# A change to a kernel

A Trainium2 kernel in Tile. Each change is traced through the code before it is run; then its result is given, and at the end why.

## The inputs

From the reference program:

~~~python
D_MODEL = 1024
BATCH = 1
SEQ = 1024
DEPTH = 1
CTX_LEN = 256
GRID_W = 64
GLA_HEADS = 4
GLA_DK = 128
GLA_DV = 256
GLA_KW = GLA_HEADS * GLA_DK
GLA_VW = GLA_HEADS * GLA_DV
GATE_RANK = 16
GATE_NORM = 16.0
CHUNK = 64
ROPE_BASE = 10000.0
POOL_WINDOWS = (2, 4, 8, 16)
POOL_GROUPS = 4
POOL_W = D_MODEL
POOL_GW = POOL_W // POOL_GROUPS
EPS = 1e-6
IN_SPLITS = (GLA_KW, GLA_KW, GLA_VW, GLA_VW, GATE_RANK, GATE_RANK, POOL_W, POOL_W, D_MODEL, D_MODEL)
D_IN = 2 * GLA_KW + 2 * GLA_VW + 2 * GATE_RANK + 2 * POOL_W + 2 * D_MODEL
kernel_name = "hybrid_gla_pool_prefix_dit"
_drawn_inputs = setup_inputs
def setup_inputs(seed: int = 0) -> dict:
    key = jax.random.key(seed)
    ks = jax.random.split(key, 24)
    f32 = jnp.float32
    nrm = lambda k, s, sc: jax.random.normal(k, s, f32) * sc
    return {
        "x": nrm(ks[0], (BATCH, SEQ, D_MODEL), 1.0),
        "c": nrm(ks[1], (BATCH, D_MODEL), 1.0),
        "ctx": nrm(ks[2], (BATCH, CTX_LEN, D_MODEL), 1.0),
        "c_ctx": nrm(ks[3], (D_MODEL,), 1.0),
        "w_mod": nrm(ks[4], (DEPTH, D_MODEL, 3 * D_MODEL), D_MODEL ** -0.5),
        "b_mod": nrm(ks[5], (DEPTH, 3 * D_MODEL), 0.01),
        "norm_g": 1.0 + nrm(ks[6], (DEPTH, D_MODEL), 0.1),
        "w_in": nrm(ks[7], (DEPTH, D_MODEL, D_IN), D_MODEL ** -0.5),
        "w_gate_up_f": nrm(ks[8], (DEPTH, GATE_RANK, GLA_KW), GATE_RANK ** -0.5),
        "b_gate_f": jax.random.uniform(ks[9], (DEPTH, GLA_KW), f32, 1.0, 5.0),
        "w_gate_up_b": nrm(ks[10], (DEPTH, GATE_RANK, GLA_KW), GATE_RANK ** -0.5),
        "b_gate_b": jax.random.uniform(ks[11], (DEPTH, GLA_KW), f32, 1.0, 5.0),
        "gla_norm_g": 1.0 + nrm(ks[12], (DEPTH, GLA_DV), 0.1),
        "w_pool": nrm(ks[13], (DEPTH, POOL_GROUPS, POOL_GW, POOL_GW), POOL_GW ** -0.5),
        "pool_scale": 1.0 + nrm(ks[14], (DEPTH, POOL_W), 0.1),
        "w_branch_a": nrm(ks[15], (DEPTH, GLA_VW, D_MODEL), GLA_VW ** -0.5),
        "w_branch_b": nrm(ks[16], (DEPTH, POOL_W, D_MODEL), POOL_W ** -0.5),
        "w_out": nrm(ks[17], (DEPTH, D_MODEL, D_MODEL), D_MODEL ** -0.5),
        "final_norm_g": 1.0 + nrm(ks[18], (D_MODEL,), 0.1),
    }
def setup_inputs(seed=0):
    import zlib
    import numpy as np
    out = dict(_drawn_inputs(seed))
    spreads = {}
    factors = {'b_mod': 4.914}
    for name, (base, spread) in spreads.items():
        noise = np.random.default_rng([zlib.crc32(name.encode()), seed]).standard_normal(out[name].shape)
        drawn = base * np.exp(spread * noise) if base else spread * noise
        out[name] = __import__('jax').numpy.asarray(drawn.astype(out[name].dtype))
    for name, factor in factors.items():
        out[name] = (out[name] * factor).astype(out[name].dtype)
    return out
~~~

## The kernel

This version passes the check below. Parts that the changes do not touch are left out, as marked.

~~~python
from contextlib import ExitStack
import numpy as np
import concourse.bass as bass
import concourse.tile as tile
from concourse import mybir
from concourse._compat import with_exitstack
F32 = mybir.dt.float32
F32R = mybir.dt.float32r
U8 = mybir.dt.uint8
AF = mybir.ActivationFunctionType
ALU = mybir.AluOpType
P = 128
D = 1024
KT = D // P
L = 1024
LC = 256
NH = 4
HALF = 512
CPH = HALF // P
INV_NORM = 1.0 / 16.0
EPS = 1e-6
LEVELS = (64, 32, 16, 8, 4, 2, 1)
WINDOWS = (2, 4, 8, 16)
PAD = 8
O_Q, O_K, O_V, O_ZA, O_LR, O_UB, O_ZB, O_GA, O_GB = 0, 512, 1024, 2048, 3072, 3104, 4128, 5152, 6176
R_C, R_CC, R_BSH, R_BSC, R_NG, R_PS, R_BF, R_BB, R_GG, N_ROWS = 0, 8, 16, 24, 32, 40, 48, 52, 56, 58
C_ID, C_ONE, C_M, C_CNT, N_CONST = 0, 128, 256, 258, 284
BUFS = dict(h=32, wr=2, wh=4, wl=4, z=2, t8=1, lr=4, s2=8, sw=2, v=8, qk=8, bx=2, A=2, kt=2, S=6, S0=4, on=1,
            tb=4, dec=4, r2=4)
BANKS = dict(pj=3, sc=2, o=1, st=1, tr=1)
@with_exitstack
def hybrid_kernel(ctx: ExitStack, tc: tile.TileContext, x, ctx_in, rows, w_mod, b_gate_row,
                  w_in, w_up_f, w_up_b, w_pool, w_a, w_b, w_out, fin_g, consts, masks, rope, out):
    nc = tc.nc
    sb = ctx.enter_context(tc.tile_pool(name="sb", bufs=1))
    ps = ctx.enter_context(tc.tile_pool(name="ps", bufs=1, space=bass.MemoryType.PSUM))
    dr = ctx.enter_context(tc.tile_pool(name="dr", bufs=1, space=bass.MemoryType.DRAM))
    n_tiles = [0]
    def T(tag, shape, dt=F32):
        n_tiles[0] += 1
        return sb.tile(shape, dt, name=f"{tag}_{n_tiles[0]}", tag=tag, bufs=BUFS[tag])
    def PT(tag):
        n_tiles[0] += 1
        return ps.tile([P, HALF], F32, name=f"p{tag}_{n_tiles[0]}", tag=tag, bufs=BANKS[tag])
    def const(name, shape, dt=F32):
        return sb.tile(shape, dt, name=name)
    def act(out, in_, func=AF.Copy, **kw):
        return nc.scalar.activation(out, in_, func, **kw)
    def tt(out, a, b, op):
        return nc.vector.tensor_tensor(out=out, in0=a, in1=b, op=op)
    def ts(out, a, s1, op0, s2=None, op1=None):
        if op1 is None:
            return nc.vector.tensor_scalar(out=out, in0=a, scalar1=s1, scalar2=None, op0=op0)
        return nc.vector.tensor_scalar(out=out, in0=a, scalar1=s1, scalar2=s2, op0=op0, op1=op1)
    def stt(out, a, s, b, op0, op1):
        return nc.vector.scalar_tensor_tensor(out=out, in0=a, scalar=s, in1=b, op0=op0, op1=op1)
    def mm(out, lhsT, rhs, start, stop):
        return nc.tensor.matmul(out, lhsT=lhsT, rhs=rhs, start=start, stop=stop)
    def load(out, in_):
        return nc.sync.dma_start(out=out, in_=in_)
    def split(hi, lo, src):
        act(hi, src)
        tt(lo, src, hi.bitcast(F32), ALU.subtract)
    def chunks(ap, n=P):
        return ap.rearrange("p (c n) -> p c n", n=n)
    cst = const("cst", [P, N_CONST])
    load(cst, consts)
    ident = cst[:, C_ID:C_ID + P]
    ones = cst[:, C_ONE:C_ONE + P]
    m_lo = cst[:, C_M:C_M + 1]
    m_sgn = cst[:, C_M + 1:C_M + 2]
    rows_sb = T("on", [N_ROWS, P])
    load(rows_sb, rows)
    cols = const("cols", [P, N_ROWS])
    pcol = PT("tr")
    nc.tensor.transpose(pcol[:, :N_ROWS], rows_sb, ident[:N_ROWS, :N_ROWS])
    silc = const("silc", [P, KT, 2])
    act(silc.rearrange("p k s -> p s k"), chunks(pcol[:, R_C:R_C + 16], KT), AF.Silu)
    act(cols, pcol[:, :N_ROWS])
    b1 = const("b1", [P, KT])
    ts(b1, cols[:, R_BSC:R_BSC + KT], 1.0, ALU.add)
    mhalf = const("mhalf", [P, 1])
    nc.vector.memset(mhalf, -0.5)
    msk = const("msk", [P, len(LEVELS), P], U8)
    pow_in = const("pow_in", [P, 10])
    rstd0 = const("rstd0", [P, 10])
    ssq = const("ssq", [P, 10, 2])
    junk = T("A", [P, HALF])
    xs = [None] * 10
    def load_x(t, tags):
        src = ctx_in[t * P:(t + 1) * P] if t < 2 else x[(t - 2) * P:(t - 1) * P]
        xs[t] = [T(tags[dh], [P, HALF]) for dh in range(2)]
        for dh in range(2):
            load(xs[t][dh], src[:, dh * HALF:(dh + 1) * HALF])
    def normalise(t):
        for dh in range(2):
            act(junk, xs[t][dh], AF.Square, accum_out=ssq[:, t, dh:dh + 1])
        tt(pow_in[:, t:t + 1], ssq[:, t, 0:1], ssq[:, t, 1:2], ALU.add)
        ts(pow_in[:, t:t + 1], pow_in[:, t:t + 1], 1.0 / D, ALU.mult, EPS, ALU.add)
        nc.gpsimd.tensor_tensor(out=rstd0[:, t:t + 1], in0=pow_in[:, t:t + 1], in1=mhalf, op=ALU.pow)
        for dh in range(2):
            ts(xs[t][dh], xs[t][dh], rstd0[:, t:t + 1], ALU.mult)
    def load_half(g):
        for t in range(4):
            load_x(2 + g * 4 + t, [("v", "qk")[g]] * 2)
        for t in range(4):
            normalise(2 + g * 4 + t)
    def low_rank_weights():
        wraw = T("wr", [P, KT, 32])
        load(wraw, w_in[:, O_LR:O_LR + 32].rearrange("(k p) n -> p k n", p=P))
        wlh, wll = T("wh", [P, KT, 32], F32R), T("wl", [P, KT, 32], F32R)
        split(wlh, wll, wraw)
        wlr = T("z", [P, KT, 2, 2, 2, 16], F32R)
        for d in range(2):
            for part, srcw in enumerate((wlh, wll)):
                for rep in range(2):
                    act(wlr[:, :, d, part, rep, :], srcw[:, :, d * 16:(d + 1) * 16].bitcast(F32))
        wup = T("wr", [P, HALF])
        for rep in range(4):
            load(wup[rep * 16:(rep + 1) * 16], w_up_f)
            load(wup[64 + rep * 16:64 + (rep + 1) * 16], w_up_b)
        wup_hi, wup_lo = T("lr", [P, HALF], F32R), T("lr", [P, HALF], F32R)
        split(wup_hi, wup_lo, wup)
        return wlr, wup_hi, wup_lo
    sA = const("sA", [P, KT, 2])
    shA = const("shA", [P, KT, 2])
    pmt = PT("o")
    sil4 = const("sil4", [P, KT, 4])
    nc.gpsimd.memset(sil4, 0.0)
    act(sil4[:, :, 0:2], silc)
    cs4 = const("cs4", [P, KT, 4], F32R)
    split(cs4[:, :, 0:2], cs4[:, :, 2:4], silc)
    for b in range(4):
        s_, half_ = b % 2, b // 2
        c0 = s_ * D + half_ * HALF
        pm = PT("st" if b % 2 else "tr")
        if b == 2:
            wlr, wup_hi, wup_lo = low_rank_weights()
            for t in range(2):
                load_x(t, ["S0", "S0"])
            for t in range(2):
                normalise(t)
        for kt in range(KT):
            w = T("h", [P, HALF])
            load(w, w_mod[kt * P:(kt + 1) * P, c0:c0 + HALF])
            if kt % 2 == 0:
                mm(pm[:4], sil4[:, kt, :], w, kt == 0, kt == KT - 1)
                continue
            hi, lo = T("wh", [P, HALF], F32R), T("wl", [P, HALF], F32R)
            split(hi, lo, w)
            mm(pm[:4], cs4[:, kt, :], hi, kt == 0, False)
            mm(pm[:4], cs4[:, kt, :], lo, False, kt == KT - 1)
        mrow = T("on", [4, HALF])
        act(mrow, pm[:4])
        for i in range(4):
            nc.tensor.transpose(pmt[:, b * 16 + i * 4:b * 16 + i * 4 + 4], mrow[:, i * P:(i + 1) * P], ident[:4, :4])
        mv = chunks(pmt[:, b * 16:b * 16 + 16], 4)
        ks = slice(half_ * 4, half_ * 4 + 4)
        col4 = lambda ap: chunks(ap, 1).to_broadcast([P, 4, 2])
        if s_ == 0:
            tt(shA[:, ks, :], mv[:, :, 2:4], col4(cols[:, R_BSH + half_ * 4:R_BSH + half_ * 4 + 4]), ALU.add)
            tt(shA[:, ks, :], shA[:, ks, :], mv[:, :, 0:2], ALU.add)
        else:
            tt(sA[:, ks, :], mv[:, :, 2:4], col4(b1[:, ks]), ALU.add)
            tt(sA[:, ks, :], sA[:, ks, :], mv[:, :, 0:2], ALU.add)
            tt(sA[:, ks, :], sA[:, ks, :], col4(cols[:, R_NG + half_ * 4:R_NG + half_ * 4 + 4]), ALU.mult)
    def modulate(kt, t0, n, c, ptag):
        pt = PT(ptag)
        for i in range(n // P):
            nc.tensor.transpose(pt[:, i * P:(i + 1) * P],
                                xs[t0 + i][kt // 4][:, (kt % 4) * P:(kt % 4 + 1) * P], ident)
        return pt[:, :n], sA[:, kt, c:c + 1], shA[:, kt, c:c + 1]
    hc = [None] * KT
    for kt in range(KT):
        if kt % 2 == 0:
            hc2 = T("s2", [P, 2, LC])
        hc[kt] = hc2[:, kt % 2, :]
        pt, sc_c, sh_c = modulate(kt, 0, LC, 1, "pj" if kt % 2 else "sc")
        act(hc[kt], pt, AF.Identity, scale=sc_c, bias=sh_c)
    hH = [[None] * KT for _ in range(2)]
    hL = [[None] * KT for _ in range(2)]
    def latent_half(g):
        for kt in range(KT):
            hH[g][kt], hL[g][kt] = T("h", [P, HALF], F32R), T("h", [P, HALF], F32R)
            pt, sc_c, sh_c = modulate(kt, 2 + g * 4, HALF, 0, "sc")
            hf = T("kt", [P, HALF])
            if kt % 2:
                act(hf, pt, AF.Identity, scale=sc_c, bias=sh_c)
                act(hH[g][kt], hf)
            else:
                act(hH[g][kt], pt, AF.Identity, scale=sc_c, bias=sh_c)
                ts(hf, pt, sc_c, ALU.mult, sh_c, ALU.add)
            tt(hL[g][kt], hf, hH[g][kt].bitcast(F32), ALU.subtract)
    def wslot(src, shape, col_scale=None):
        _, nk, n = shape
        per = HALF // n
        parts = []
        with tc.high_priority():
            raw = T("wr", shape)
            load(raw, src)
            if col_scale is not None:
                tt(raw, raw, col_scale.rearrange("p (k n) -> p k n", k=1).to_broadcast(shape), ALU.mult)
            for k0 in range(0, nk, per):
                kn = min(per, nk - k0)
                hi, lo = T("wh", [P, kn, n], F32R), T("wl", [P, kn, n], F32R)
                split(hi, lo, raw[:, k0:k0 + kn, :])
                parts += [(hi[:, i, :], lo[:, i, :]) for i in range(kn)]
        return parts
    def wcols(w, c0, n=P):
        return w[:, c0:c0 + n].rearrange("(k p) n -> p k n", p=P)
    def wquad(w, c0, col_scale=None):
        parts = []
        for kh in range(2):
            src = w[kh * HALF:(kh + 1) * HALF, c0:c0 + 256]
            parts += wslot(src.rearrange("(k p) n -> p k n", p=P), [P, 4, 256], col_scale)
        return parts
    def proj_t(w, rhs_hi, rhs_lo, n):
        pt = PT("pj")
        nk = len(w)
        for k in range(nk):
            whi, wlo = w[k]
            mm(pt[:, :n], whi, rhs_hi[k], k == 0, False)
            mm(pt[:, :n], whi, rhs_lo[k], False, False)
            mm(pt[:, :n], wlo, rhs_hi[k], False, k == nk - 1)
        return pt
    def proj_n(w, lhs_hi, lhs_lo, tok):
        pt = PT("pj")
        for k in range(KT):
            whi, wlo = w[k]
            mm(pt[:, :256], lhs_hi[k][:, tok], whi, k == 0, False)
            mm(pt[:, :256], lhs_hi[k][:, tok], wlo, False, False)
            mm(pt[:, :256], lhs_lo[k][:, tok], whi, False, k == KT - 1)
        return pt
    R = [None] * 3
    def low_rank(seg, rh, rl):
        n = LC if seg == 0 else HALF
        pt = PT("pj")
        for k in range(KT):
            wl_k = wlr[:, k].rearrange("p d a r n -> p (d a r n)")
            if seg == 0:
                mm(pt[:, :n], wl_k.bitcast(F32), rh[k], k == 0, k == KT - 1)
            else:
                mm(pt[:, :n], wl_k, rh[k], k == 0, False)
                mm(pt[:, :n], wl_k, rl[k], False, k == KT - 1)
        hi_t, t_t = T("sw", [P, HALF], F32R), T("sw", [P, HALF])
        act(hi_t[:, :n], pt[:, :n])
        act(t_t[:, :n], pt[:, :n], scale=m_lo)
        R[seg] = T("lr", [P, HALF], F32R)
        stt(R[seg][:, :n], hi_t[:, :n].bitcast(F32), m_sgn, t_t[:, :n], ALU.mult, ALU.add)
    def gate_in(pt, h, d, seg, n):
        rr = R[seg][64 * d:64 * d + 64, :n]
        for i, w in enumerate((wup_hi, wup_lo)):
            mm(pt, w[64 * d:64 * d + 64, h * P:(h + 1) * P], rr, i == 0, i == 1)
        return cols[:, R_BF + 4 * d + h:R_BF + 4 * d + h + 1]
    def scan(out, src, init):
        nc.vector.tensor_tensor_scan(out=out, data0=ones[:, :out.shape[-1]], data1=src, initial=init,
                                     op0=ALU.mult, op1=ALU.add)
    S0 = [None] * NH
    def ctx_gates():
        e = T("t8", [P, NH, 2, LC])
        xm = [T("bx", [P, 2, 2, LC]) for _ in range(2)]
        for h in range(NH):
            pt = PT("o")
            for d in range(2):
                pd = pt[:, d * LC:(d + 1) * LC]
                bcol = gate_in(pd, h, d, 0, LC)
                act(e[:, h, d, :], pd, AF.Abs, bias=bcol)
                ts(xm[h // 2][:, h % 2, d, :], pd, bcol, ALU.add, 0.0, ALU.min)
        act(e, e, AF.Exp, scale=-1.0)
        act(e, e, AF.Ln, bias=1.0)
        for h in range(NH):
            ls = xm[h // 2][:, h % 2]
            tt(ls, ls, e[:, h], ALU.subtract)
            for c in range(2):
                c0, c1 = c * P, (c + 1) * P
                scan(e[:, h, 0, c0:c1], ls[:, 0, c0:c1], e[:, h, 0, c0 - 1:c0] if c else 0.0)
            scan(e[:, h, 1, 1:P], ls[:, 1, 0:P - 1], 0.0)
            scan(e[:, h, 1, P:LC], ls[:, 1, P - 1:LC - 1], e[:, h, 1, P - 1:P])
        nc.gpsimd.memset(e[:, :, 1, 0:1], 0.0)
        return e
    def transpose_k(src, tag):
        pt = PT("tr")
        for i in range(CPH):
            nc.tensor.transpose(pt[:, i * P:(i + 1) * P], src[:, i * P:(i + 1) * P], ident)
        kT = T(tag, [P, CPH, P])
        act(kT, chunks(pt))
        return kT
    def ctx_weights(src, shape):
        n_ctx[0] += 1
        w = T("z" if n_ctx[0] % 3 == 2 else "wr", shape)
        load(w, src)
        return w
    n_ctx = [0]
    def ctx_proj(h):
        wk = ctx_weights(wcols(w_in, O_K + h * P), [P, KT, P])
        pc = PT("pj")
        for k in range(KT):
            mm(pc[:, :LC], wk[:, k, :], hc[k], k == 0, k == KT - 1)
        kc = T("s2", [P, LC])
        act(kc, pc[:, :LC])
        vc = T("S", [P, 2, 256])
        pv = chunks(PT("pj"), 256)
        wv = []
        for kh in range(2):
            src = w_in[kh * HALF:(kh + 1) * HALF, O_V + h * 256:O_V + (h + 1) * 256]
            wv.append(ctx_weights(src.rearrange("(k p) n -> p k n", p=P), [P, 4, 256]))
        for t in range(2):
            for k in range(KT):
                mm(pv[:, t, :], hc[k][:, t * P:(t + 1) * P], wv[k // 4][:, k % 4, :], k == 0, k == KT - 1)
        act(vc, pv)
        return kc, vc
    def ctx_state(h, kc, vc):
        bc, xc = e_ctx[:, h, 0, :], e_ctx[:, h, 1, :]
        kk = T("bx", [P, 2, LC])
        tt(kk[:, 0, :], bc[:, LC - 1:LC].to_broadcast([P, LC]), bc, ALU.subtract)
        act(kk[:, 0, :], kk[:, 0, :], AF.Exp, scale=INV_NORM)
        act(kk[:, 1, :], xc, AF.Exp, scale=INV_NORM)
        tt(kk, kk, kc.rearrange("p (d n) -> p d n", d=1).to_broadcast([P, 2, LC]), ALU.mult)
        kT = transpose_k(kk.rearrange("p d n -> p (d n)"), "on")
        pt = PT("st")
        for d in range(2):
            for c in range(2):
                mm(pt[:, d * 256:(d + 1) * 256], kT[:, d * 2 + c, :], vc[:, c, :], c == 0, c == 1)
        S0[h] = T("S0", [P, 2, 256])
        act(S0[h], chunks(pt, 256))
    def rope_apply(pt, hf, scale):
        q = T("qk", [P, HALF])
        act(q, pt, scale=scale)
        sw = T("sw", [P, HALF])
        for a in range(2):
            for b in range(2):
                o = a * 64 + b * 32
                i = a * 64 + (1 - b) * 32
                load(sw[o:o + 32], q[i:i + 32])
        sl = slice(hf * HALF, (hf + 1) * HALF)
        tt(q, q, cosT[:, sl], ALU.mult)
        tt(sw, sw, sinT[:, sl], ALU.mult)
        tt(q, q, sw, ALU.add)
        return q
    def head_proj(h):
        st = {"q": [None, None], "k": [None, None], "v": []}
        wv = wquad(w_in, O_V + h * 256)
        for t in range(8):
            if t % 2 == 0:
                vt = T("v", [P, 2, 256])
            pt = proj_n(wv, hH[t // CPH], hL[t // CPH], slice((t % CPH) * P, (t % CPH + 1) * P))
            act(vt[:, t % 2, :], pt[:, :256])
            st["v"].append(vt[:, t % 2, :])
        wk = wslot(wcols(w_in, O_K + h * P), [P, KT, P])
        for hf in range(2):
            st["k"][hf] = rope_apply(proj_t(wk, hH[hf], hL[hf], HALF), hf, 1.0)
        wq = wslot(wcols(w_in, O_Q + h * P), [P, KT, P])
        for hf in range(2):
            st["q"][hf] = rope_apply(proj_t(wq, hH[hf], hL[hf], HALF), hf, float(P) ** -0.5)
        return st
    def gates(h):
        e, xm, tb = [None, None], [None, None], [None, None]
        for hf in (1, 0):
            e[hf] = T("bx", [P, 2, HALF])
            xm[hf] = [T("s2", [P, HALF]) for _ in range(2)]
            for d in range(2):
                pt = PT("pj")
                bcol = gate_in(pt, h, d, hf + 1, HALF)
                act(e[hf][:, d, :], pt, AF.Abs, bias=bcol)
                ts(xm[hf][d], pt, bcol, ALU.add, 0.0, ALU.min)
        for hf in (1, 0):
            act(e[hf], e[hf], AF.Exp, scale=-1.0)
        for hf in (1, 0):
            act(e[hf], e[hf], AF.Ln, bias=1.0)
        for hf in (1, 0):
            for d in range(2):
                tt(xm[hf][d], xm[hf][d], e[hf][:, d, :], ALU.subtract)
            bt, xt = e[hf][:, 0, :], e[hf][:, 1, :]
            for c in range(CPH):
                c0, c1 = c * P, (c + 1) * P
                scan(xt[:, c0 + 1:c1], xm[hf][1][:, c0:c1 - 1], 0.0)
                scan(bt[:, c0:c1], xm[hf][0][:, c0:c1], 0.0)
            nc.gpsimd.memset(chunks(xt)[:, :, 0:1], 0.0)
            tb[hf] = T("tb", [P, CPH])
            tt(tb[hf], chunks(xt)[:, :, P - 1], chunks(xm[hf][1])[:, :, P - 1], ALU.add)
        return [t[:, 0, :] for t in e], [t[:, 1, :] for t in e], tb
    def scaled_exp(dst, src, k):
        act(dst, src, AF.Exp, scale=INV_NORM)
        tt(dst, dst, k, ALU.mult)
    def level_scores(hl, li, A, q, k, B, X):
        nb = HALF // (2 * hl)
        Bv, Xv = chunks(B, 2 * hl), chunks(X, 2 * hl)
        bm = Bv[:, :, hl - 1:hl].to_broadcast([P, nb, hl])
        xm = Xv[:, :, hl:hl + 1].to_broadcast([P, nb, hl])
        eq = T("s2", [P, HALF])
        eqv = chunks(eq, 2 * hl)
        tt(eqv[:, :, hl:], Bv[:, :, hl:], bm, ALU.subtract)
        tt(eqv[:, :, :hl], xm, Xv[:, :, :hl], ALU.subtract)
        scaled_exp(eq, eq, q)
        ek = k
        if hl > 1:
            ek = T("s2", [P, HALF])
            ekv = chunks(ek, 2 * hl)
            tt(ekv[:, :, :hl], bm, Bv[:, :, :hl], ALU.subtract)
            tt(ekv[:, :, hl:], Xv[:, :, hl:], xm, ALU.subtract)
            scaled_exp(ek, ek, k)
        pl = PT("sc")
        for c in range(CPH):
            cs = slice(c * P, (c + 1) * P)
            mm(pl[:, cs], ek[:, cs], eq[:, cs], True, True)
        nc.vector.copy_predicated(A, msk[:, li:li + 1, :].to_broadcast([P, CPH, P]), chunks(pl))
    def gla(h, st):
        q, k, v = st["q"], st["k"], st["v"]
        B, X, TB = gates(h)
        wz = [wslot(wcols(w_in, O_ZA + h * 256 + m * P), [P, KT, P]) for m in range(2)]
        ga = [T("z", [P, L + 2 * PAD]) for _ in range(2)]
        for m in range(2):
            for hf in range(2):
                act(ga[m][:, hf * HALF:(hf + 1) * HALF], proj_t(wz[m], hH[hf], hL[hf], HALF))
            act(ga[m][:, :L], ga[m][:, :L], AF.Silu)
        ST = [T("S", [P, 2, 256]) for _ in range(6)]
        slots = [t[:, i, :] for t in ST for i in range(2)]
        Sb = slots[:7] + [S0[h][:, 1, :]]
        Sf = [S0[h][:, 0, :]] + slots[7:11] + slots[:3]
        dec = [None, None]
        for hf in (1, 0):
            dec[hf] = T("dec", [P, 2, CPH])
            act(dec[hf][:, 0, :], chunks(B[hf])[:, :, P - 1], AF.Exp, scale=INV_NORM)
            act(dec[hf][:, 1, :], TB[hf], AF.Exp, scale=INV_NORM)
        for hf in (1, 0):
            kb = T("s2", [P, HALF])
            scaled_exp(kb, X[hf], k[hf])
            kT = transpose_k(kb, "kt")
            for c in range(CPH - 1, -1, -1):
# ... lines 430 to 432 left out
                if c % 2 == 1:
                    pt = chunks(PT("st"), 256)
                mm(pt[:, c % 2, :], kT[:, c, :], v[ch], True, True)
                stt(Sb[ch - 1], Sb[ch], dec[hf][:, 1, c:c + 1], pt[:, c % 2, :], ALU.mult, ALU.add)
        for hf in range(2):
            A = T("A", [P, CPH, P])
            pd = PT("sc")
            for c in range(CPH):
                cs = slice(c * P, (c + 1) * P)
                mm(pd[:, cs], k[hf][:, cs], q[hf][:, cs], True, True)
            stt(A, chunks(pd), 2.0, ident.rearrange("p (c n) -> p c n", c=1).to_broadcast([P, CPH, P]),
                ALU.mult, ALU.mult)
            for li, hl in enumerate(LEVELS):
                level_scores(hl, li, A, q[hf], k[hf], B[hf], X[hf])
# ... lines 447 to 455 left out
            for c in range(CPH):
# ... lines 457 to 459 left out
                if c % 2 == 0:
                    pt = chunks(PT("st"), 256)
                mm(pt[:, c % 2, :], kT[:, c, :], v[ch], True, True)
                stt(Sf[ch + 1], Sf[ch], dec[hf][:, 0, c:c + 1], pt[:, c % 2, :], ALU.mult, ALU.add)
            for cp in range(2):
                po = chunks(PT("o"), 256)
                on = T("on", [P, 2, 256])
                r2 = T("r2", [P, 3, 2])
                for j in range(2):
                    c = cp * 2 + j
                    ch = hf * CPH + c
                    cs = slice(c * P, (c + 1) * P)
                    mm(po[:, j, :], A[:, c, :], v[ch], True, False)
                    mm(po[:, j, :], qf[:, cs], Sf[ch], False, False)
                    mm(po[:, j, :], qb[:, cs], Sb[ch], False, True)
                    act(on[:, j, :], po[:, j, :], AF.Square, accum_out=r2[:, 0, j:j + 1])
                ts(r2[:, 1, :], r2[:, 0, :], 1.0 / 256, ALU.mult, EPS, ALU.add)
                nc.gpsimd.tensor_tensor(out=r2[:, 2, :], in0=r2[:, 1, :], in1=mhalf.to_broadcast([P, 2]), op=ALU.pow)
                for j in range(2):
                    act(on[:, j, :], po[:, j, :], scale=r2[:, 2, j:j + 1])
                ptr = PT("tr")
                for m in range(2):
                    for j in range(2):
                        nc.tensor.transpose(ptr[:, m * 256 + j * P:m * 256 + (j + 1) * P],
                                            on[:, j, m * P:(m + 1) * P], ident)
                for m in range(2):
                    ch = hf * CPH + cp * 2
                    gs = ga[m][:, ch * P:(ch + 2) * P]
                    stt(gs, ptr[:, m * 256:(m + 1) * 256], cols[:, R_GG + m:R_GG + m + 1], gs,
                        ALU.mult, ALU.mult)
        for m in range(2):
            load(ga_dram[2 * h + m], ga[m][:, :L])
    low_rank(0, hc, None)
    kv = [ctx_proj(0)]
    load_half(0)
    e_ctx = ctx_gates()
    latent_half(0)
    load_half(1)
    kv.append(ctx_proj(1))
    low_rank(1, hH[0], hL[0])
    latent_half(1)
    ctx_state(0, *kv[0])
    ctx_state(1, *kv[1])
    kv.append(ctx_proj(2))
    low_rank(2, hH[1], hL[1])
    kv.append(ctx_proj(3))
    ctx_state(2, *kv[2])
    ctx_state(3, *kv[3])
    msk_f = T("t8", [P, len(LEVELS), P])
    load(msk_f, masks)
    nc.vector.tensor_copy(msk, msk_f)
    rope_t = T("t8", [P, 2, L])
    load(rope_t, rope)
    cosT, sinT = rope_t[:, 0, :], rope_t[:, 1, :]
    ga_dram = [dr.tile([P, L], F32, name=f"ga{i}") for i in range(2 * NH)]
    st = head_proj(0)
    for h in range(NH):
        gla(h, st)
        if h + 1 < NH:
            st = head_proj(h + 1)
    def pool_gate(g):
        zb = [[None, None], [None, None]]
        for m in range(2):
            wz = wslot(wcols(w_in, O_ZB + g * 256 + m * P), [P, KT, P])
            for hf in range(2):
                zb[m][hf] = T("qk", [P, HALF])
                act(zb[m][hf], proj_t(wz, hH[hf], hL[hf], HALF), AF.Silu)
        return zb
    OPS = ("R11", "T2", "T3", "T1", "R21", "T4", "R22")
    gb_dram = [{n: dr.tile([P, HALF], F32, name=f"gb{g}_{n}") for n in OPS} for g in range(4)]
    cnt0 = [C_CNT + sum(WINDOWS[:g]) - g for g in range(4)]
    def pool_pad():
        u = T("t8", [P, 2, L + 2 * PAD])
        nc.gpsimd.memset(u[:, :, :PAD], 0.0)
        nc.gpsimd.memset(u[:, :, PAD + L:], 0.0)
        return u
    def pool_u(g):
        u = pool_pad()
        for m in range(2):
            wu = wslot(wcols(w_in, O_UB + g * 256 + m * P), [P, KT, P])
            for hf in range(2):
                act(u[:, m, PAD + hf * HALF:PAD + (hf + 1) * HALF], proj_t(wu, hH[hf], hL[hf], HALF))
        return u
    def pool_diff(g, u):
# ... lines 544 to 553 left out
        sv = s[cur][:, PAD:PAD + L]
        for c0, n, t0 in ((cnt0[g], half, 0), (cnt0[g] + half, half - 1, L - half + 1)):
            if n:
                tt(sv[:, t0:t0 + n], sv[:, t0:t0 + n], cst[:, c0:c0 + n], ALU.mult)
        stt(sv, sv, 1.0 / w, u[:, PAD:PAD + L], ALU.mult, ALU.subtract)
        res = []
        for hf in range(2):
# ... lines 561 to 576 left out
    def pool_mix(g, d, zb):
        wp = wslot(w_pool[g].rearrange("(k p) n -> p k n", p=P), [P, 2, 256])
        for m in range(2):
            kt = 2 * g + m
            wpm = [tuple(t[:, m * P:(m + 1) * P] for t in pair) for pair in wp]
            for hf in range(2):
                pt = proj_t(wpm, [d[i][hf][0] for i in range(2)], [d[i][hf][1] for i in range(2)], HALF)
                z_ = zb[m][hf]
                stt(z_, pt, cols[:, R_PS + kt:R_PS + kt + 1], z_, ALU.mult, ALU.mult)
        block_values(g, zb[0][0], zb[0][1], zb[1][1], zb[1][0])
# ... lines 587 to 602 left out
    def half(ap, hf):
        return ap[:, hf * HALF:(hf + 1) * HALF]
    def f(t):
        return t.bitcast(F32)
    def block_operands(o, val):
        def put(n, v):
            if n not in o:
                o[n] = slot2(tags[n])
                split(*o[n], v)
# ... lines 612 to 622 left out
    def operands_h(g, tags, temps):
        k0, k1 = 2 * g, 2 * g + 1
        o = {"R11": (hH[0][k0], hL[0][k0]), "R21": (hH[0][k1], hL[0][k1]), "R22": (hH[1][k1], hL[1][k1])}
        val = [T(t, [P, HALF]) for t in temps]
        for v, (hf, kt) in zip(val, ((0, k0), (1, k0), (1, k1), (0, k1))):
            tt(v, f(hH[hf][kt]), f(hL[hf][kt]), ALU.add)
        return block_operands(o, val + [tags])
    def operands_dram(src, tags):
        o = {}
        for n in OPS:
            raw = T("qk", [P, HALF])
            load(raw, src[n])
            o[n] = slot2(tags[n])
            split(*o[n], raw)
        return o
    n_pieces = [0]
    piece_tag = ["h"]
    def block_weights(w, c0):
        raw = [T("wr", [P, 4, 256]) for _ in range(2)]
        for j in range(2):
            load(raw[j], w[:, c0:c0 + 256].rearrange("(g j p) n -> j p g n", j=2, p=P)[j])
        (l11, l21), (l12, l22) = [(r[:, :, :P], r[:, :, P:]) for r in raw]
        def piece():
            n_pieces[0] += 1
            th, tl = (("wh", "wl"), ("wh", "wl"), (piece_tag[0],) * 2)[n_pieces[0] % 3]
            return T(th, [P, 4, P], F32R), T(tl, [P, 4, P], F32R)
        res = {}
        def put(n, v):
            res[n] = piece()
            split(*res[n], v)
# ... lines 653 to 665 left out
    PRODUCTS = (("L11", "R11"), ("S2", "T2"), ("S3", "T3"), ("S1", "T1"), ("L12", "R21"), ("L22", "T4"), ("S4", "R22"))
    BANK_CYCLE = ("pj", "sc", "pj", "sc", "pj")
    n_banks = [0]
    def block_product(w, c0, ops, outs, post, by_rows=False, pre=None):
        with tc.high_priority():
            wt = block_weights(w, c0)
# ... lines 672 to 674 left out
        def part(pt, i, g):
            (a_hi, a_lo), (x_hi, x_lo) = wt[PRODUCTS[i][0]], ops[g][PRODUCTS[i][1]]
            mm(pt, a_hi[:, g, :], x_hi, g == 0, False)
            mm(pt, a_hi[:, g, :], x_lo, False, False)
            mm(pt, a_lo[:, g, :], x_hi, False, g == 3)
# ... lines 680 to 715 left out
    order = (3, 2, 1, 0)
    def pool_gate_blocks(g, by_rows=False):
        outs = [[T("qk", [P, HALF]) for _ in range(2)] for _ in range(2)]
        block_product(w_in, O_ZB + g * 256, h_ops, outs,
                      lambda m, hf: act(outs[m][hf], outs[m][hf], AF.Silu), by_rows)
        return outs
    def pool_u_blocks(g, by_rows=False):
        u = pool_pad()
        outs = [[u[:, m, PAD + hf * HALF:PAD + (hf + 1) * HALF] for hf in range(2)] for m in range(2)]
        block_product(w_in, O_UB + g * 256, h_ops, outs, lambda m, hf: None, by_rows)
        return u
    def add_h_ops():
        k = len(h_ops)
        h_ops.append(operands_h(k, {n: t[k] for n, t in h_tags.items()},
                                ("A", "A", "sw", "sw") if k < 3 else ("wh", "wh", "wl", "wl")))
    def out_tiles(tag="s2"):
        return [[T(tag, [P, HALF]) for _ in range(2)] for _ in range(2)]
    sg_dram = [[dr.tile([P, L], F32, name=f"sg{i}_{m}") for m in range(KT)] for i in range(2)]
    def gate_pair(i, mp, tag="s2"):
        outs = out_tiles(tag)
        def post(m, hf):
            act(outs[m][hf], outs[m][hf], AF.Sigmoid)
            load(half(sg_dram[i][2 * mp + m], hf), outs[m][hf])
        block_product(w_in, (O_GB, O_GA)[i] + mp * 256, h_ops, outs, post)
# ... lines 740 to 755 left out
    def release_order(tags):
        return [tags[n][g] for n in OPS for g in range(4)]
    def op_tags(lists):
        return {n: [lists[g][i] for g in range(4)] for i, n in enumerate(OPS)}
# ... lines 760 to 762 left out
    mb_dram = [dr.tile([P, L], F32, name=f"mb{m}") for m in range(KT)]
# ... lines 764 to 766 left out
    def gb_operands(g):
        return operands_dram(gb_dram[g], {n: b_tags[n][g] for n in OPS})
# ... lines 769 to 776 left out
    def pool_out(mp):
        outs, sg = out_tiles(), {}
        def pre():
            for m, hf in ((1, 1), (0, 0), (1, 0), (0, 1)):
                sg[m, hf] = T("qk", [P, HALF])
                load(sg[m, hf], half(sg_dram[0][2 * mp + m], hf))
        def post(m, hf):
            tt(outs[m][hf], outs[m][hf], sg[m, hf], ALU.mult)
            load(half(mb_dram[2 * mp + m], hf), outs[m][hf])
        block_product(w_b, mp * 256, gb_ops, outs, post, mp == 0, pre)
# ... lines 787 to 793 left out
    for kt in range(KT):
        for hf in range(2):
# ... lines 796 to 805 left out
        for hf in range(2):
# ... lines 807 to 826 left out
        for hf in range(2):
# ... lines 828 to 832 left out
        for dh in range(2):
# ... lines 834 to 838 left out
    def finish(t):
        ts(yst[:, t, 1:2], yss[:, t, 3:4], 1.0 / D, ALU.mult, yst[:, t, 0:1], ALU.add)
        nc.gpsimd.tensor_tensor(out=yst[:, t, 2:3], in0=yst[:, t, 1:2], in1=mhalf, op=ALU.pow)
        for dh in range(2):
            act(y[t][dh], y[t][dh], scale=yst[:, t, 2:3])
            load(out[t * P:(t + 1) * P, dh * HALF:(dh + 1) * HALF], y[t][dh])
# ... lines 845 to 867 left out
    c0 = C_CNT
# ... lines 869 to 877 left out
        same = (i[:, None] // (2 * h)) == (i[None, :] // (2 * h))
# ... lines 879 to 892 left out
def kernel(**inputs):
    import concourse.bacc as bacc
    from concourse.bass_utils import run_bass_kernel_spmd
    def get(name):
        return np.ascontiguousarray(inputs[name])
# ... lines 898 to 911 left out
    args = [nc.dram_tensor(n, a.shape, mybir.dt.from_np(a.dtype), kind="ExternalInput").ap()
            for n, a in arrays.items()]
    args.append(nc.dram_tensor("out", (L, D), F32, kind="ExternalOutput").ap())
# ... lines 915 to 919 left out
~~~

## The check

Each version is built for the chip and then run in the instruction-level simulator with its race detector on. The run must end, and the outputs must be finite and agree with the reference within bounds. A version can fail by a data race, a semaphore race, a deadlock, NaN or inf, wrong values, a read of memory that it has not written, or a refusal by the build. The simulator fills memory that was never written with NaN and refuses most reads of bytes that still belong to an earlier tile. Tile gives a tile its slot at its first write; tiles of one tag take their slots in the order in which the code first writes them, while other ready work may be reordered; a deadlock over slots is found when the kernel is built.

## Change 1, to the kernel above

~~~diff
--- before.py
+++ after.py
@@ -1,4 +1,4 @@
-from contextlib import ExitStack
+from contextlib import ExitStack, nullcontext
 import numpy as np
 import concourse.bass as bass
 import concourse.tile as tile
@@ -87,9 +87,11 @@
     ssq = const("ssq", [P, 10, 2])
     junk = T("A", [P, HALF])
     xs = [None] * 10
-    def load_x(t, tags):
+    def load_x(t):
+        tag = "S0" if t < 2 else "v" if t < 6 else "qk"
+        loaded.append(t)
         src = ctx_in[t * P:(t + 1) * P] if t < 2 else x[(t - 2) * P:(t - 1) * P]
-        xs[t] = [T(tags[dh], [P, HALF]) for dh in range(2)]
+        xs[t] = [T(tag, [P, HALF]) for dh in range(2)]
         for dh in range(2):
             load(xs[t][dh], src[:, dh * HALF:(dh + 1) * HALF])
     def normalise(t):
@@ -100,11 +102,6 @@
         nc.gpsimd.tensor_tensor(out=rstd0[:, t:t + 1], in0=pow_in[:, t:t + 1], in1=mhalf, op=ALU.pow)
         for dh in range(2):
             ts(xs[t][dh], xs[t][dh], rstd0[:, t:t + 1], ALU.mult)
-    def load_half(g):
-        for t in range(4):
-            load_x(2 + g * 4 + t, [("v", "qk")[g]] * 2)
-        for t in range(4):
-            normalise(2 + g * 4 + t)
     def low_rank_weights():
         wraw = T("wr", [P, KT, 32])
         load(wraw, w_in[:, O_LR:O_LR + 32].rearrange("(k p) n -> p k n", p=P))
@@ -130,19 +127,20 @@
     act(sil4[:, :, 0:2], silc)
     cs4 = const("cs4", [P, KT, 4], F32R)
     split(cs4[:, :, 0:2], cs4[:, :, 2:4], silc)
+    token_tiles = [2, 3, 4, 5, 6, 7, 8, 9, 0, 1]
+    loaded = []
     for b in range(4):
         s_, half_ = b % 2, b // 2
         c0 = s_ * D + half_ * HALF
         pm = PT("st" if b % 2 else "tr")
-        if b == 2:
+        if b == 1:
             wlr, wup_hi, wup_lo = low_rank_weights()
-            for t in range(2):
-                load_x(t, ["S0", "S0"])
-            for t in range(2):
-                normalise(t)
         for kt in range(KT):
             w = T("h", [P, HALF])
             load(w, w_mod[kt * P:(kt + 1) * P, c0:c0 + HALF])
+            if kt % 2 == 1 and token_tiles and b * KT + kt > 0:
+                load_x(token_tiles.pop(0))
+                normalise(loaded[-1])
             if kt % 2 == 0:
                 mm(pm[:4], sil4[:, kt, :], w, kt == 0, kt == KT - 1)
                 continue
@@ -170,32 +168,35 @@
             nc.tensor.transpose(pt[:, i * P:(i + 1) * P],
                                 xs[t0 + i][kt // 4][:, (kt % 4) * P:(kt % 4 + 1) * P], ident)
         return pt[:, :n], sA[:, kt, c:c + 1], shA[:, kt, c:c + 1]
-    hc = [None] * KT
-    for kt in range(KT):
-        if kt % 2 == 0:
-            hc2 = T("s2", [P, 2, LC])
-        hc[kt] = hc2[:, kt % 2, :]
-        pt, sc_c, sh_c = modulate(kt, 0, LC, 1, "pj" if kt % 2 else "sc")
-        act(hc[kt], pt, AF.Identity, scale=sc_c, bias=sh_c)
     hH = [[None] * KT for _ in range(2)]
     hL = [[None] * KT for _ in range(2)]
+    def split_rows(kt, t0, n, c, hi, lo):
+        pt, sc_c, sh_c = modulate(kt, t0, n, c, "sc")
+        hf = T("kt", [P, n])
+        if kt % 2:
+            act(hf, pt, AF.Identity, scale=sc_c, bias=sh_c)
+            act(hi, hf)
+        else:
+            act(hi, pt, AF.Identity, scale=sc_c, bias=sh_c)
+            ts(hf, pt, sc_c, ALU.mult, sh_c, ALU.add)
+        tt(lo, hf, hi.bitcast(F32), ALU.subtract)
     def latent_half(g):
         for kt in range(KT):
             hH[g][kt], hL[g][kt] = T("h", [P, HALF], F32R), T("h", [P, HALF], F32R)
-            pt, sc_c, sh_c = modulate(kt, 2 + g * 4, HALF, 0, "sc")
-            hf = T("kt", [P, HALF])
-            if kt % 2:
-                act(hf, pt, AF.Identity, scale=sc_c, bias=sh_c)
-                act(hH[g][kt], hf)
-            else:
-                act(hH[g][kt], pt, AF.Identity, scale=sc_c, bias=sh_c)
-                ts(hf, pt, sc_c, ALU.mult, sh_c, ALU.add)
-            tt(hL[g][kt], hf, hH[g][kt].bitcast(F32), ALU.subtract)
+            split_rows(kt, 2 + g * 4, HALF, 0, hH[g][kt], hL[g][kt])
+    hcH, hcL = [None] * KT, [None] * KT
+    def context_rows():
+        for kt in range(KT):
+            if kt % 2 == 0:
+                hc2, lc2 = T("S", [P, 2, LC], F32R), T("v", [P, 2, LC], F32R)
+            hcH[kt], hcL[kt] = hc2[:, kt % 2, :], lc2[:, kt % 2, :]
+            split_rows(kt, 0, LC, 1, hcH[kt], hcL[kt])
+    ahead = [False]
     def wslot(src, shape, col_scale=None):
         _, nk, n = shape
         per = HALF // n
         parts = []
-        with tc.high_priority():
+        with tc.high_priority() if ahead[0] else nullcontext():
             raw = T("wr", shape)
             load(raw, src)
             if col_scale is not None:
@@ -237,11 +238,8 @@
         pt = PT("pj")
         for k in range(KT):
             wl_k = wlr[:, k].rearrange("p d a r n -> p (d a r n)")
-            if seg == 0:
-                mm(pt[:, :n], wl_k.bitcast(F32), rh[k], k == 0, k == KT - 1)
-            else:
-                mm(pt[:, :n], wl_k, rh[k], k == 0, False)
-                mm(pt[:, :n], wl_k, rl[k], False, k == KT - 1)
+            mm(pt[:, :n], wl_k, rh[k], k == 0, False)
+            mm(pt[:, :n], wl_k, rl[k], False, k == KT - 1)
         hi_t, t_t = T("sw", [P, HALF], F32R), T("sw", [P, HALF])
         act(hi_t[:, :n], pt[:, :n])
         act(t_t[:, :n], pt[:, :n], scale=m_lo)
@@ -257,27 +255,30 @@
                                      op0=ALU.mult, op1=ALU.add)
     S0 = [None] * NH
     def ctx_gates():
-        e = T("t8", [P, NH, 2, LC])
+        e = [T("z", [P, 2, 2, LC]) for _ in range(2)]
         xm = [T("bx", [P, 2, 2, LC]) for _ in range(2)]
         for h in range(NH):
             pt = PT("o")
             for d in range(2):
                 pd = pt[:, d * LC:(d + 1) * LC]
                 bcol = gate_in(pd, h, d, 0, LC)
-                act(e[:, h, d, :], pd, AF.Abs, bias=bcol)
+                act(e[h // 2][:, h % 2, d, :], pd, AF.Abs, bias=bcol)
                 ts(xm[h // 2][:, h % 2, d, :], pd, bcol, ALU.add, 0.0, ALU.min)
-        act(e, e, AF.Exp, scale=-1.0)
-        act(e, e, AF.Ln, bias=1.0)
+        for t in e:
+            act(t, t, AF.Exp, scale=-1.0)
+        for t in e:
+            act(t, t, AF.Ln, bias=1.0)
         for h in range(NH):
-            ls = xm[h // 2][:, h % 2]
-            tt(ls, ls, e[:, h], ALU.subtract)
+            ls, eh = xm[h // 2][:, h % 2], e[h // 2][:, h % 2]
+            tt(ls, ls, eh, ALU.subtract)
             for c in range(2):
                 c0, c1 = c * P, (c + 1) * P
-                scan(e[:, h, 0, c0:c1], ls[:, 0, c0:c1], e[:, h, 0, c0 - 1:c0] if c else 0.0)
-            scan(e[:, h, 1, 1:P], ls[:, 1, 0:P - 1], 0.0)
-            scan(e[:, h, 1, P:LC], ls[:, 1, P - 1:LC - 1], e[:, h, 1, P - 1:P])
-        nc.gpsimd.memset(e[:, :, 1, 0:1], 0.0)
-        return e
+                scan(eh[:, 0, c0:c1], ls[:, 0, c0:c1], eh[:, 0, c0 - 1:c0] if c else 0.0)
+            scan(eh[:, 1, 1:P], ls[:, 1, 0:P - 1], 0.0)
+            scan(eh[:, 1, P:LC], ls[:, 1, P - 1:LC - 1], eh[:, 1, P - 1:P])
+        for t in e:
+            nc.gpsimd.memset(t[:, :, 1, 0:1], 0.0)
+        return [e[h // 2][:, h % 2] for h in range(NH)]
     def transpose_k(src, tag):
         pt = PT("tr")
         for i in range(CPH):
@@ -285,33 +286,22 @@
         kT = T(tag, [P, CPH, P])
         act(kT, chunks(pt))
         return kT
-    def ctx_weights(src, shape):
-        n_ctx[0] += 1
-        w = T("z" if n_ctx[0] % 3 == 2 else "wr", shape)
-        load(w, src)
-        return w
-    n_ctx = [0]
-    def ctx_proj(h):
-        wk = ctx_weights(wcols(w_in, O_K + h * P), [P, KT, P])
-        pc = PT("pj")
-        for k in range(KT):
-            mm(pc[:, :LC], wk[:, k, :], hc[k], k == 0, k == KT - 1)
+    def ctx_k(wk):
         kc = T("s2", [P, LC])
-        act(kc, pc[:, :LC])
+        act(kc, proj_t(wk, hcH, hcL, LC)[:, :LC])
+        return kc
+    def ctx_v(wv):
         vc = T("S", [P, 2, 256])
-        pv = chunks(PT("pj"), 256)
-        wv = []
-        for kh in range(2):
-            src = w_in[kh * HALF:(kh + 1) * HALF, O_V + h * 256:O_V + (h + 1) * 256]
-            wv.append(ctx_weights(src.rearrange("(k p) n -> p k n", p=P), [P, 4, 256]))
         for t in range(2):
-            for k in range(KT):
-                mm(pv[:, t, :], hc[k][:, t * P:(t + 1) * P], wv[k // 4][:, k % 4, :], k == 0, k == KT - 1)
-        act(vc, pv)
-        return kc, vc
+            act(vc[:, t, :], proj_n(wv, hcH, hcL, slice(t * P, (t + 1) * P))[:, :256])
+        return vc
+    def weights_k(h):
+        return wslot(wcols(w_in, O_K + h * P), [P, KT, P])
+    def weights_v(h):
+        return wquad(w_in, O_V + h * 256)
     def ctx_state(h, kc, vc):
-        bc, xc = e_ctx[:, h, 0, :], e_ctx[:, h, 1, :]
-        kk = T("bx", [P, 2, LC])
+        bc, xc = e_ctx[h][:, 0, :], e_ctx[h][:, 1, :]
+        kk = T("kt", [P, 2, LC])
         tt(kk[:, 0, :], bc[:, LC - 1:LC].to_broadcast([P, LC]), bc, ALU.subtract)
         act(kk[:, 0, :], kk[:, 0, :], AF.Exp, scale=INV_NORM)
         act(kk[:, 1, :], xc, AF.Exp, scale=INV_NORM)
@@ -337,21 +327,31 @@
         tt(sw, sw, sinT[:, sl], ALU.mult)
         tt(q, q, sw, ALU.add)
         return q
-    def head_proj(h):
-        st = {"q": [None, None], "k": [None, None], "v": []}
-        wv = wquad(w_in, O_V + h * 256)
+    def head_v(h, st):
+        wv = weights_v(h)
         for t in range(8):
             if t % 2 == 0:
                 vt = T("v", [P, 2, 256])
             pt = proj_n(wv, hH[t // CPH], hL[t // CPH], slice((t % CPH) * P, (t % CPH + 1) * P))
             act(vt[:, t % 2, :], pt[:, :256])
             st["v"].append(vt[:, t % 2, :])
-        wk = wslot(wcols(w_in, O_K + h * P), [P, KT, P])
+        return wv
+    def head_k(h, st):
+        wk = weights_k(h)
         for hf in range(2):
             st["k"][hf] = rope_apply(proj_t(wk, hH[hf], hL[hf], HALF), hf, 1.0)
+        return wk
+    def head_q(h, st):
         wq = wslot(wcols(w_in, O_Q + h * P), [P, KT, P])
         for hf in range(2):
             st["q"][hf] = rope_apply(proj_t(wq, hH[hf], hL[hf], HALF), hf, float(P) ** -0.5)
+    def new_head():
+        return {"q": [None, None], "k": [None, None], "v": []}
+    def head_proj(h):
+        st = new_head()
+        head_v(h, st)
+        head_k(h, st)
+        head_q(h, st)
         return st
     def gates(h):
         e, xm, tb = [None, None], [None, None], [None, None]
@@ -404,9 +404,9 @@
             cs = slice(c * P, (c + 1) * P)
             mm(pl[:, cs], ek[:, cs], eq[:, cs], True, True)
         nc.vector.copy_predicated(A, msk[:, li:li + 1, :].to_broadcast([P, CPH, P]), chunks(pl))
-    def gla(h, st):
+    def gla(h, st, decays):
         q, k, v = st["q"], st["k"], st["v"]
-        B, X, TB = gates(h)
+        B, X, TB = decays
         wz = [wslot(wcols(w_in, O_ZA + h * 256 + m * P), [P, KT, P]) for m in range(2)]
         ga = [T("z", [P, L + 2 * PAD]) for _ in range(2)]
         for m in range(2):
@@ -489,34 +489,35 @@
                         ALU.mult, ALU.mult)
         for m in range(2):
             load(ga_dram[2 * h + m], ga[m][:, :L])
-    low_rank(0, hc, None)
-    kv = [ctx_proj(0)]
-    load_half(0)
-    e_ctx = ctx_gates()
     latent_half(0)
-    load_half(1)
-    kv.append(ctx_proj(1))
     low_rank(1, hH[0], hL[0])
     latent_half(1)
-    ctx_state(0, *kv[0])
-    ctx_state(1, *kv[1])
-    kv.append(ctx_proj(2))
     low_rank(2, hH[1], hL[1])
-    kv.append(ctx_proj(3))
-    ctx_state(2, *kv[2])
-    ctx_state(3, *kv[3])
-    msk_f = T("t8", [P, len(LEVELS), P])
+    msk_f = T("bx", [P, len(LEVELS), P])
     load(msk_f, masks)
     nc.vector.tensor_copy(msk, msk_f)
     rope_t = T("t8", [P, 2, L])
     load(rope_t, rope)
     cosT, sinT = rope_t[:, 0, :], rope_t[:, 1, :]
+    st = new_head()
+    wk = head_k(0, st)
+    head_q(0, st)
+    context_rows()
+    low_rank(0, hcH, hcL)
+    kc = ctx_k(wk)
+    e_ctx = ctx_gates()
+    decays = gates(0)
+    wv = head_v(0, st)
+    ctx_state(0, kc, ctx_v(wv))
+    ahead[0] = True
+    for h in range(1, NH):
+        ctx_state(h, ctx_k(weights_k(h)), ctx_v(weights_v(h)))
     ga_dram = [dr.tile([P, L], F32, name=f"ga{i}") for i in range(2 * NH)]
-    st = head_proj(0)
     for h in range(NH):
-        gla(h, st)
+        gla(h, st, decays)
         if h + 1 < NH:
             st = head_proj(h + 1)
+            decays = gates(h + 1)
     def pool_gate(g):
         zb = [[None, None], [None, None]]
         for m in range(2):
~~~

### Trace

1. The diff in order, without judgement.
 - Import of `nullcontext`. `load_x(t)` picks tag S0, v or qk itself, and `load_half` goes.
 - In the `w_mod` loop, token tiles are loaded on odd `kt`, and `low_rank_weights()` moves from b == 2 to b == 1.
 - The float context rows `hc` (tag s2) become split rows `hcH` (tag S) and `hcL` (tag v) in `context_rows()`, through `split_rows` (tag kt, bank sc).
 - `wslot` takes high priority only once `ahead[0]` is set.
 - `low_rank` uses the two-product form for every segment.
 - `ctx_gates` keeps `e` in two z tiles instead of one t8 tile.
 - For head 0, `ctx_k`/`ctx_v` share the weights of the latent path; `kk` moves from bx to kt.
 - `head_proj` is cut into v, k and q parts; `gla` takes `decays`.
 - The main sequence is reordered: `low_rank(1)`, `low_rank(2)`, masks (bx), head 0 k and q, then `context_rows`, `low_rank(0)`, `ctx_gates`, `gates(0)`.

2. Token loads. Does the list empty, and is each tile ready before use? Trip b=0 loads at kt 1, 3, 5, 7 (tiles 2 to 5), b=1 loads 6 to 9, and b=2 loads 0 and 1 at kt 1 and 3. `load_x` appends to `loaded` before `normalise(loaded[-1])`, and `loaded = []` is bound before the loop. Tiles 2 to 5 use 4 x 2 = 8 v slots, 6 to 9 use 8 qk slots, 0 and 1 use 4 S0 slots: exactly the pools. All are written before `modulate` transposes them.

3. `low_rank_weights` at b == 1. It takes wr, two wh/wl pieces, one z (`wlr`) and two lr tiles (`wup_hi`, `wup_lo`). The wh/wl pieces have their last readers, the `act` copies into `wlr`, inside the function, so they go round. `wlr` keeps one z slot and the `wup` pair keeps two lr slots onward.

4. Context rows. `hc2` takes 4 of 6 S slots, `lc2` 4 of 8 v slots. The v slots held x tiles 2 to 5, last read in `latent_half(0)`, which comes first. `head_v(0)` then adds 4 v tiles: 4 + 4 = 8, full but sufficient. `vc` rotates through the 2 spare S slots, each freed by its `ctx_state`. The S tile is [P,2,256], 2048 bytes in either dtype. This closes.

5. Shared weights. `wk` holds 2 wh and 2 wl; `head_q` takes the other 2 and 2. `weights_v(0)` needs 4 and 4, and comes after `ctx_k(wk)`, the last read of `wk`. `wv` is read by `head_v` and `ctx_v` with no wh tile in between. No cycle on wh or wl.

6. bx and z. bx = 2: `msk_f` (7 x 128 x 4 = 3584 bytes, against 4096 for `xm`) ends at its `tensor_copy`; `xm` then takes both slots. `gates(0)` writes its two bx tiles after the last `xm` reads in `ctx_gates`. z = 2: the first `e` takes the spare slot, the second takes that of `wlr`, last read in `low_rank(0)`, which precedes it in code. Both close on the condition that `low_rank(0)` and `ctx_gates` can run.

7. Tag lr, with `lr=4`, which the diff does not alter. Do five live tiles meet four slots? The printed writers are `wup_hi, wup_lo = T("lr", ...), T("lr", ...)` and `R[seg] = T("lr", [P, HALF], F32R)`. In the old order: `wup_hi`, `wup_lo`, R[0] from `low_rank(0)`, R[1] from `low_rank(1)`, and then R[2]. R[0] was read only by `ctx_gates` (`gate_in(pd, h, d, 0, LC)`), which was written before `low_rank(2)`. So the fifth tile found the slot of R[0] free.

8. The new order: slot 1 `wup_hi`, slot 2 `wup_lo`, slot 3 R[1] at `low_rank(1)`, slot 4 R[2] at `low_rank(2)`. The fifth first write is the `stt(R[seg][:, :n], ...)` of `low_rank(0)`. Which slot can it get? `gates(h)` calls `gate_in(pt, h, d, hf + 1, HALF)` for hf 1 and 0, reading R[2] and R[1] and both `wup` tiles. That happens for h = 0 before the loop and for h = 1, 2, 3 by `decays = gates(h + 1)`. All four tiles therefore keep their last readers in `gates(3)`.

9. Could `gates(3)` run before R[0] exists? Its first writes of bx come after the bx tiles of `ctx_gates` and of `gates(0)` to `gates(2)`. `xm` in `ctx_gates` is written by `ts(xm..., pd, bcol, ...)`, with `pd` from `gate_in` on R[0]. Tiles of one tag are first written in code order, so bx for `gates(0)` waits for `xm`, which needs R[0]. Also `gla(0)` reads `S0[0]`, which `ctx_state` builds from `e_ctx`, again from R[0]. The chain is R[0] waits for an lr slot, the slot waits for `gates(3)`, and `gates(3)` waits for `ctx_gates`, which reads R[0]. Reordering of ready work does not break it, since nothing in it is ready.

10. Could a slot be free because R[0] is smaller, or under another tag? Its shape is [P, HALF] under the same tag, and a slot belongs to one live tile. `low_rank` writes only `:n`, which changes nothing. The cycle stands.

11. Remaining places. `kk` in kt is 2 x 256 x 4 = 2048 bytes, the size of the other kt tiles, and its reader `transpose_k` follows directly. `kc` (s2) plus the four `xm` of `gates(0)` make 5 of 8. `proj_n(wv, hcH, hcL, ...)` slices 256-column rows at 0 and 128, in bounds. The z tile of 4096 bytes fits under the 4160 bytes of `ga`. The F32R operands pair with F32R in the new `low_rank` products. The tb pool of 4 covers the two tiles of `gates(h)`. None of these fails ahead of the lr cycle.

12. Weighing. The left-out lines of `gla` cannot free R[1] before `gates(3)`, whose read is printed. The lr cycle is certain on every schedule and would be met while the build assigns slots, before any simulated value or race exists. The forecast is a deadlock over the slots of tag lr, at the first write of R[0] in `low_rank(0, hcH, hcL)`.

Verdict before the run: it deadlocks (chance of passing: 3 in 100).

### Result

The version deadlocked.

~~~text
DeadlockException: Deadlock detected!
Tile t8_973_5481 (needed by I-5482, InstMemset from kernel.py::534) is waiting for a slot of tag 't8' of pool 'sb' (bufs=1); all of that tag's slots are held by t8_177_668.
Tile lr_227_915 (needed by I-916, InstTensorScalarPtr from kernel.py::56) is waiting for a slot of tag 'lr' of pool 'sb' (bufs=4); all of that tag's slots are held by lr_139_552, lr_175_663, lr_37_213, lr_38_214.
Tile wh_281_1372 (needed by I-1374, InstActivation from kernel.py::48) is waiting for a slot of tag 'wh' of pool 'sb' (bufs=4); all of that tag's slots are held by wh_251_1068, wh_253_1072, wh_256_1078, wh_258_1082.
Tile ppj_247_1031 (needed by I-1032, InstMatmult from kernel.py::58) is waiting for a slot of tag 'pj' of pool 'ps' (bufs=3); all of that tag's slots are held by ppj_241_1013, ppj_242_1018, ppj_246_1026.
Tile wr_292_1417 (needed by I-1418, InstDMACopy from kernel.py::60) is waiting for a slot of tag 'wr' of pool 'sb' (bufs=2); all of that tag's slots are held by wr_280_1370, wr_287_1407.
If the tiles on a line above must be live at the same time, raise bufs= for their tag or give some of them another tag.
  line 916, in kernel: with tile.TileContext(nc) as tc:
~~~

## Trying a fix

Steps 7 to 9 found this fault: lr_227_915 is R[0], first written by the stt of low_rank(0), while lr_37_213 and lr_38_214 are the wup pair and lr_139_552 and lr_175_663 are R[1] and R[2]. The t8, wh, pj and wr lines follow from it.

~~~diff
--- before.py
+++ after.py
@@ -244,5 +244,5 @@
         act(hi_t[:, :n], pt[:, :n])
         act(t_t[:, :n], pt[:, :n], scale=m_lo)
-        R[seg] = T("lr", [P, HALF], F32R)
+        R[seg] = T("lr" if seg else "S0", [P, HALF], F32R)
         stt(R[seg][:, :n], hi_t[:, :n].bitcast(F32), m_sgn, t_t[:, :n], ALU.mult, ALU.add)
     def gate_in(pt, h, d, seg, n):
~~~

Tag lr now holds exactly four of these five tiles. R[0] takes an S0 slot after context_rows has read token tiles 0 and 1; S0[0] to S0[2] take the other three, and S0[3] takes the slot that ctx_gates releases, since ctx_gates needs no state tile. The slot size stays 2048 bytes, so SBUF does not grow. The remaining risk is a later slot or value fault that the build had not reached. Chance of passing: 88 in 100.

The patched version passed the check.

The pass confirms the cause, and with it that the `t8`, `wh`, `pj` and `wr` lines followed from it; the patched version was not run on a chip. The patch cures the fault for the check and undoes no line of the change. By the code it gives up no overlap: `R[seg]` of segment 0 already needs all context rows, and `S0[3]` already needs the last `gate_in` of `ctx_gates`. The other remedy that the message names is a larger `lr` in `BUFS`; it takes 2048 bytes more per partition.

## Why change 1 failed

The rule comes from how Tile gives out slots: a tile needs a free slot of its tag at its first write, and a slot is free only once every use of the tile in it is over. A cycle closes when every slot of the tag is held by a tile with a use still to come that depends on the waiting tile. The earlier order was protected because the gates of the context were written before `low_rank(2)`, so four slots did for five tiles. The patched version leaves four of those five tiles in the tag.

On a chip. The build stops while the instructions are being ordered, so no program exists and nothing reaches a chip.

The trace in hindsight. The forecast was right, and by the real cause. Steps 8 and 9 decided it and hold, and the pass of the patched version bears them out.

A false detail, in step 11: `kk` is 2048 bytes, "the size of the other kt tiles". The context rows write `T("kt", [P, n])` with n = 256, so 1024 bytes; the slot is sized to the largest, so the conclusion stands.

The trace touched the left-out lines of `gla` only in step 12, where the verdict does not rest on them.

To carry over. When a reordering moves the first write of a tile past others of its tag, list every tile of that tag still to be used at that point and compare the count with `bufs`. If they fill the slots, ask of each whether its last use depends on the waiting tile, for instance through data, through a slot of another tag or through the order of first writes in another tag; one slot whose uses do not depend on it in any way is enough to avoid the deadlock.
